# A change to a kernel

A Trainium2 kernel in raw Bass. Each change is traced through the code before it is run; then its result is given, and at the end why.

## The inputs

From the reference program:

~~~python
D_MODEL = 1024
BATCH = 1
SEQ = 512
DEPTH = 2
CTX_LEN = 256
GRID_W = 64
N_EVEN = (DEPTH + 1) // 2
N_ODD = DEPTH // 2
N_MOD = 9
D_FF = 2816
NORM_EPS = 1e-6
NEG_INF = -1e30
ROPE_BASE = 10000.0
NA_HEADS = 8
NA_HD = 64
NA_WIN_H = 8
NA_WIN_W = 16
NA_QB_W = 16
NA_KB_W = NA_QB_W + NA_WIN_W
NA_PROJ = 3 * NA_HEADS * NA_HD
DN_HEADS = 4
DN_DK = 128
DN_DV = 128
DN_CONV = 5
DN_CHUNK = 64
DN_QKV = DN_HEADS * (2 * DN_DK + DN_DV)
DN_PROJ = DN_QKV + DN_HEADS * DN_DV + 4 * DN_HEADS
EVEN_PROJ = NA_PROJ + DN_PROJ
EVEN_MIX_W = NA_HEADS * NA_HD + DN_HEADS * DN_DV
SWA_HEADS = 16
SWA_KV_HEADS = 4
SWA_HD = 64
SWA_WINDOW = 128
SWA_BLOCK = 128
ODD_PROJ = (SWA_HEADS + 2 * SWA_KV_HEADS) * SWA_HD
ODD_MIX_W = SWA_HEADS * SWA_HD
kernel_name = "hybrid_na_deltanet_swa_prefix_dit"
_drawn_inputs = setup_inputs
def setup_inputs(seed: int = 0) -> dict:
    key = jax.random.key(seed)
    ks = jax.random.split(key, 20)
    f32 = jnp.float32
    def nrm(k, shape, fan_in, gain=1.0):
        return jax.random.normal(k, shape, f32) * (gain * fan_in ** -0.5)
    dt = jnp.exp(jax.random.uniform(ks[14], (N_EVEN, 2, DN_HEADS), f32, math.log(1e-3), math.log(1e-1)))
    return {
        "x": jax.random.normal(ks[0], (BATCH, SEQ, D_MODEL), f32),
        "c": jax.random.normal(ks[1], (BATCH, D_MODEL), f32),
        "ctx": jax.random.normal(ks[2], (BATCH, CTX_LEN, D_MODEL), f32),
        "c_ctx": jax.random.normal(ks[3], (D_MODEL,), f32),
        "ada_w": nrm(ks[4], (DEPTH, D_MODEL, N_MOD * D_MODEL), D_MODEL, 0.5),
        "ada_b": 0.02 * jax.random.normal(ks[5], (DEPTH, N_MOD * D_MODEL), f32),
        "norm_g": 1.0 + 0.02 * jax.random.normal(ks[6], (DEPTH, 3, D_MODEL), f32),
        "ffn_w_up": nrm(ks[7], (DEPTH, 2, D_MODEL, 2 * D_FF), D_MODEL),
        "ffn_w_down": nrm(ks[8], (DEPTH, 2, D_FF, D_MODEL), D_FF),
        "even_w_in": nrm(ks[9], (N_EVEN, D_MODEL, EVEN_PROJ), D_MODEL),
        "even_w_out": nrm(ks[10], (N_EVEN, EVEN_MIX_W, D_MODEL), EVEN_MIX_W),
        "na_rpb": 0.1 * jax.random.normal(ks[11], (N_EVEN, NA_HEADS, 2 * NA_WIN_H - 1, 2 * NA_WIN_W - 1), f32),
        "dn_conv_w": nrm(ks[12], (N_EVEN, DN_CONV, DN_QKV), DN_CONV),
        "dn_a_log": jnp.log(jax.random.uniform(ks[13], (N_EVEN, 2, DN_HEADS), f32, 1.0, 16.0)),
        "dn_dt_bias": dt + jnp.log(-jnp.expm1(-dt)),
        "dn_norm_w": 1.0 + 0.02 * jax.random.normal(ks[15], (N_EVEN, DN_DV), f32),
        "odd_w_in": nrm(ks[16], (N_ODD, D_MODEL, ODD_PROJ), D_MODEL),
        "odd_w_out": nrm(ks[17], (N_ODD, ODD_MIX_W, D_MODEL), ODD_MIX_W),
        "swa_sink": jax.random.normal(ks[18], (N_ODD, SWA_HEADS), f32),
        "final_norm_g": 1.0 + 0.02 * jax.random.normal(ks[19], (D_MODEL,), f32),
    }
def setup_inputs(seed=0):
    import zlib
    import numpy as np
    out = dict(_drawn_inputs(seed))
    spreads = {}
    factors = {'norm_g': 7.243,
     'na_rpb': 23.609,
     'dn_norm_w': 8.0,
     'swa_sink': 8.0,
     'final_norm_g': 8.127}
    for name, (base, spread) in spreads.items():
        noise = np.random.default_rng([zlib.crc32(name.encode()), seed]).standard_normal(out[name].shape)
        drawn = base * np.exp(spread * noise) if base else spread * noise
        out[name] = __import__('jax').numpy.asarray(drawn.astype(out[name].dtype))
    for name, factor in factors.items():
        out[name] = (out[name] * factor).astype(out[name].dtype)
    return out
~~~

## The kernel

This version passes the check below. Parts that the changes do not touch are left out, as marked.

~~~python
import numpy as np
import concourse.bass as bass
from concourse import mybir
from contextlib import ExitStack
D = 1024
T_LAT, T_CTX = 512, 256
T = T_LAT + T_CTX
P = 128
KD = D // P
DEPTH = 2
N_MOD = 9
D_FF = 2816
# ... lines 13 to 17 left out
HD = 64
GRID_W, ROWS = 64, T_LAT // 64
NA_PROJ = 3 * NA_HEADS * HD
DN_QKV = DN_HEADS * 3 * P
CONV = 5
RAW_SLOTS, SPLIT_SLOTS = 4, 3
ADA_BUFS = 3
ADA_FIRST = KD
ADA_LAG = 4
# ... lines 27 to 33 stand in the diff
TU = T + 2
AT = 512 - TU // 2 + 1
U_CTX, U_LAT = 1, 1 + T_CTX
def segments(layer, f):
    return [LAT] if (layer, f) == (DEPTH - 1, 1) else [LAT, CTX]
def ffn_products(layer, f):
    items = []
    j = 0
    for part, n in enumerate(PARTS):
# ... lines 43 to 82 left out
def attention_products(units):
    items = []
    for k in range(len(units) + PT_LAG):
        late = units[k - PT_LAG:k - PT_LAG + 1] if k >= PT_LAG else []
        items += [("PT", u) for u in late]
        items += [("S", u) for u in units[k:k + 1]]
        items += [("O", u) for u in late]
# ... lines 90 to 95 stand in the diff
    return u % (4 if u < 24 else 2) == (3 if u < 24 else 1)
def even_products():
    s = [("proj", 0, w, i) for w in ("dq", "dk", "dv") for i in range(4)] + [("proj", 0, "ab", 0)]
# ... lines 99 to 101 left out
    for i, x in enumerate([("proj", 0, w, i) for w in ("nq", "nk", "nv") for i in range(4)]):
        s += [x] + norms[i:i + 1] + ([("cum",)] if x == ("proj", 0, "nv", 2) else [])
    both = lambda kind, *r: [(kind, r[0], d, *r[1:]) for d in range(2)]
# ... lines 105 to 148 left out
def build(nc, a, out, items):
# ... lines 150 to 154 left out
    number = {x: i for i, x in enumerate(items)}
    plan = ada_plan(items)
    ada_order = ada_chunks(0, [0]) + [c for i in sorted(plan) for c in plan[i]]
    ada_no = {c: n for n, c in enumerate(ada_order)}
    term_no = {c[:2]: n for n, c in enumerate([c for c in ada_order[ADA_FIRST:] if c[2] == KD - 1])}
    on_dve = lambda n: 2 * n
    norm_no = {x: i for i, x in enumerate([x for x in items if x[0] == "norm"])}
    glu_no = {x[1:]: i for i, x in enumerate([x for x in items if x[0] == "up"])}
    no = {kind: {x: i for i, x in enumerate([x for x in items if x[0] == kind])} for kind in {x[0] for x in items}}
# ... lines 164 to 170 stand in the diff
    residuals = []
    for x in items:
        if x[0] in RESIDUAL:
            residuals.append(x)
        elif x[0] == "norm" and residuals:
            for i, y in enumerate(residuals[-KD:]):
# ... lines 177 to 187 left out
    with ExitStack() as ctx:
        def sb(name, shape, dt=f32):
            return ctx.enter_context(nc.sbuf_tensor(name, shape, dt))
# ... lines 191 to 196 left out
        ada_w = [sb(f"ada_w{i}", [P, D]) for i in range(ADA_BUFS)]
        cb = sb("cb", [P, 2, D])
        ada_b = sb("ada_b", [P, DEPTH, N_MOD, KD])
        norm_g = sb("norm_g", [P, DEPTH * 3 + 1, KD])
        mod = sb("mod", [P, DEPTH, N_MOD, KD, 2])
        mean_w = sb("mean_w", [P, P])
        ones_w = sb("ones_w", [P, P])
        ident = sb("ident", [P, P])
        eps = sb("eps", [P, 1])
# ... lines 206 to 212 stand in the diff
        rstd = sb("rstd", [P, TU])
        oss = sb("oss", [P, STEPS, 4])
        sink8 = sb("sink8", [P, 16])
        rpb_s = sb("rpb_s", [P, 63])
        smx, snb, sden, srec = (sb(n, [P, 56, 2]) for n in ("smx", "snb", "sden", "srec"))
        def region(name):
            guard = ExitStack()
            return guard, lambda n, shape, dt=f32: guard.enter_context(nc.sbuf_tensor(n, shape, dt))
        guard_u, ub = region("u")
        uh = ub("uh", [P, KD, TU], f32r)
        ul = ub("ul", [P, KD, TU], f32r)
        guard, tb = region("start")
        scale_w = [tb(f"scale_w{i}", [P, D]) for i in range(KD)]
        ada_start = [tb(f"ada_start{i}", [P, D]) for i in range(ADA_FIRST)]
        guard.close()
# ... lines 228 to 236 stand in the diff
        o_acc = db("o_acc", [P, STEPS, 4 * P])
        masks = db("masks", [P, 8, P])
        couple = db("couple", [P, LEVELS - 2, HALF])
# ... lines 240 to 245 left out
        guard.close()
        guard, nb = region("neighbourhood")
        nqk = nb("nqk", [P, 2, 4, T])
# ... lines 249 to 255 stand in the diff
        guard.close()
        guard_u.close()
        guard, ob = region("windowed")
        sq_q = ob("sq_q", [P, KD, T_LAT])
        sw_k, sw_vt = ob("sw_k", [P, 2, T]), ob("sw_vt", [P, STEPS, 2 * P])
        guard_r, rb = region("rotary")
        sw_v = rb("sw_v", [P, 2, T])
        rope_c, rope_s = rb("rope_c", [P, T_LAT]), rb("rope_s", [P, T_LAT])
# ... lines 264 to 270 stand in the diff
        guard, wb = region("deltanet work")
        dE, dEM, dEQ, dA, dAT, dQS = ([wb(f"{n}{i}", [P, 4, P]) for i in range(4)] for n in ("dE", "dEM", "dEQ", "dA", "dAT", "dQS"))
        guard.close()
# ... lines 274 to 277 left out
        zt = [t[:, 0:4 * P] for t in (std, sumsq, sq[0], sq[1])]
# ... lines 279 to 285 left out
        bias = [ada_w[i][:, :].rearrange("p (a k) -> p a k", a=2) for i in range(3)]
# ... lines 287 to 295 left out
        psum = ctx.enter_context(nc.psum_tensor("psum", [P, 4096], f32))
# ... lines 297 to 309 left out
        product_done = sem("product_done")
# ... lines 311 to 323 left out
        (o_summed, o_std, o_inv, o_normed, dny_read, dny_hi, dny_lo) = (sem("dn_" + n) for n in
            "o_summed o_std o_inv o_normed y_read y_hi y_lo".split())
# ... lines 326 to 328 left out
        masks_loaded, table_made, bias_made, nv_loaded, nqk_loaded, m8_loaded, rope_loaded = (sem(n) for n in
            "masks_loaded table_made bias_made nv_loaded nqk_loaded m8_loaded rope_loaded".split())
        bias_loaded = [sem(f"bias_loaded{i}") for i in range(3)]
        rpb_loaded, rpb_scaled, rpb_stored, bias_masked, bias_zeroed = (sem(n) for n in
            "rpb_loaded rpb_scaled rpb_stored bias_masked bias_zeroed".split())
# ... lines 334 to 342 stand in the diff
        def work(x):
            return 2 * (x[1] % 2) + x[2]
        def group(x):
# ... lines 346 to 352 left out
        def released(x):
# ... lines 354 to 364 left out
                return [(r_ready, group(x) - 1), (qs_ready, group(x) - 1)]
            if kind == "S":
                return [(max_done, 2 * x[1] + 2)]
# ... lines 368 to 374 stand in the diff
                return [(rows_ready, 1)]
            if kind == "dnT":
                return [(at_ready, 2 * n), (qk_ready, n)]
            return [({"norm": std_ready, "l2": l2_std,
                      "cum": cum_read, "dnA": lmat_done, "dnN": n_ready, "dnY": y_ready, "dnX": x_ready, "dnV": kd_ready,
                      "dnU": vn_ready, "dnO": o_ready, "dny": dny_read, "vt": v_read, "rope": rope_done, "abt": ab_read}[kind], n)]
# ... lines 381 to 408 left out
        tenants, before = {}, {}
# ... lines 410 to 419 left out
        def banks_of(x):
            return psum[:, 512 * place[x][0]:512 * sum(place[x])]
# ... lines 422 to 491 left out
        def width(u):
            return P * len(attention(u, 0)[2])
        def scores(x, a_):
            pair = banks_of(x)
            return pair[:, 1024 * a_:1024 * a_ + width(x[1])] if x[1] >= 24 else pair[:, 512 * a_:512 * a_ + width(x[1])]
        def prob(u, a_):
            return prob_e[u % PROBS][:, a_, 0:width(u)] if u < 24 else prob_o[u % PROBS][:, a_, 1:1 + width(u)]
        def added(u, a_):
            if u < 16:
                return bias[u % 3][:, a_, :]
            if u < 24:
                return bias[0][:, 0, 2 * P:4 * P]
# ... lines 504 to 511 stand in the diff
        def group_bank(x):
            u = x[1]
            return banks_of(x) if u < 24 else banks_of(x)[:, 256 * (u % 4 // 2):256 * (u % 4 // 2) + 256]
# ... lines 515 to 570 left out
        def _(sp):
# ... lines 572 to 637 left out
            for x in items:
# ... lines 639 to 710 left out
                if x[0] == "S" and 1 <= x[1] < 14:
                    sp.wait_ge(max_done, 2 * x[1])
# ... lines 713 to 725 left out
        def _(pool):
            nc.gpsimd.memset(eps[:, :], EPS).then_inc(eps_set, 1)
            nc.gpsimd.memset(rstd[:, 0:1], 1.0).then_inc(ones_set, 1)
            nc.gpsimd.memset(rstd[:, TU - 1:TU], 1.0).then_inc(ones_set, 1)
            done = [FUSED]
            def split_up_to(n_slots):
                while done[0] < min(n_slots, len(slots)):
                    n = done[0]
                    _, k, w = slots[n]
                    pool.wait_ge(lo_split, n)
                    pool.wait_ge(hi_split, n + 1)
# ... lines 737 to 745 stand in the diff
                    pool.wait_ge(rpb_loaded, 16)
                    nc.gpsimd.tensor_scalar(rpb_s[0:120, :], rpb_s[0:120, :], float(HD) ** 0.5, 1.0, ALU.mult, ALU.mult) \
                        .then_inc(rpb_scaled, 1)
                if x[0] == "dnA":
# ... lines 750 to 753 left out
                    nc.gpsimd.tensor_tensor(below_tile(x[1], d), decay_tile(x[1], d), over_heads(STRICT[d]), ALU.mult).then_inc(em_ready, 1)
# ... lines 755 to 757 left out
                elif x[0] == "dnT":
                    d, n, b = x[2], group(x), work(x)
                    pool.wait_ge(a_ready, n + 1)
                    nc.gpsimd.tensor_tensor(dX[b][:, :, :], dA[b][:, :, :], over_heads(LEVEL[d]), ALU.mult).then_inc(x1_ready, 1)
                    pool.wait_ge(at_ready, 2 * n + 1)
                    pool.wait_ge(eq_ready, n + 1)
                    nc.gpsimd.tensor_tensor(dY[b][:, :, :], dAT[b][:, :, :], over_heads(LEVEL[1 - d]), ALU.mult).then_inc(y1_ready, 1)
                elif x[0] == "proj" and x[1] == 0:
# ... lines 766 to 777 left out
                    if n == 13:
# ... lines 779 to 781 left out
                        for i in range(3):
                            nc.gpsimd.memset(bias[i][:, :, 2 * P:4 * P], 0.0).then_inc(bias_zeroed, 1)
                if x[0] == "S":
                    u = x[1]
                    if u >= 24:
                        if u == 24:
                            pool.wait_ge(sink_scaled, 1)
                            pool.wait_ge(rope_done, 10)
                            pool.wait_ge(v_read, 7)
                        if u >= 24 + PROBS:
# ... lines 792 to 801 stand in the diff
            def split_up_to(n_slots):
                while done[0] < min(n_slots, len(slots)):
                    n = done[0]
# ... lines 805 to 808 left out
                    nc.scalar.activation(wh[n % SPLIT_SLOTS][:, 0:k * w], raw[n % RAW_SLOTS][:, 0:k * w],
                                         ACT.Copy).then_inc(hi_split, 1)
                    done[0] += 1
            def square(m, i):
                k = KD * m + i
                if k >= 2:
# ... lines 815 to 823 stand in the diff
                        act.wait_ge(o_summed, j)
                    for hd in range(4):
                        ins = nc.scalar.activation(o_square[hd], o_acc[:, DNY[j], P * hd:P * hd + P], ACT.Square,
                                                   accum_out=oss[:, j, hd:hd + 1])
                    ins.then_inc(o_summed, 1)
            def o_roots(first, last):
                act.wait_ge(o_summed, last)
                nc.scalar.activation(oss[:, first:last, :], oss[:, first:last, :], ACT.Sqrt, bias=eps[:, :],
                                     scale=1.0 / P).then_inc(o_std, 1)
            def decay_factor(st, d):
# ... lines 834 to 837 left out
                nc.scalar.activation(t, t, ACT.Exp, scale=-1.0).then_inc(decay_ready, 1)
            def y_high(x):
                u = x[1]
                act.wait_ge(product_done, number[x] + 1)
                dst, src = y_target(uh if u < 24 else ah, u), y_source(group_bank(x), u)
                for k in range(dst.shape[1]):
                    ins = nc.scalar.activation(dst[:, k], src[:, k], ACT.Copy)
                ins.then_inc(y_hi, 1)
# ... lines 846 to 849 left out
            def late_high(x, q):
# ... lines 851 to 858 left out
                for v, (lo, hi) in enumerate((LAT, CTX)):
                    ins = nc.scalar.activation(high[:, q, u_cols(lo, hi)], h[:, q, lo:hi], ACT.Copy,
                                               scale=mod[:, m // 3, 3 * (m % 3) + 1, q, v:v + 1])
# ... lines 862 to 866 left out
            def finish_product(x):
# ... lines 868 to 924 left out
                elif x[2] == "v":
                    for (lo, hi), t, b in parts:
                        ins = nc.scalar.activation(sw_v[:, x[3], lo:hi], t, ACT.Identity, bias=b)
                    ins.then_inc(odd_read, 1)
                else:
                    r = rope_no(x)
                    if r >= 2:
                        act.wait_ge(rope_done, r - 1)
# ... lines 933 to 937 left out
                    nc.scalar.activation(to, t, ACT.Identity, bias=b).then_inc(odd_read, 1)
            def gates():
# ... lines 940 to 942 left out
                nc.scalar.activation(sp_e[:, :, :], sp_a[:, :, :], ACT.Exp, scale=-1.0).then_inc(gate_chain, 1)
                nc.scalar.activation(ea[:, :], rows[:, 0:8], ACT.Exp).then_inc(gate_chain, 1)
                act.wait_ge(gate_chain, 3)
                nc.scalar.activation(sp_a[:, :, :], sp_e[:, :, :], ACT.Ln, bias=1.0).then_inc(gate_chain, 1)
# ... lines 947 to 966 left out
            for x in items:
                i = number[x]
                split_up_to(sum(number[y] <= i + 2 for y, _, _ in slots))
                if x[0] == "norm":
# ... lines 971 to 975 left out
                    if x == final:
                        nc.scalar.activation(std[:, 0:T_LAT // P], banks_of(x).rearrange("p (t c) -> p t c", c=512)[:, :, 0], ACT.Sqrt,
                                             bias=eps[:, :]).then_inc(std_ready, 1)
                        continue
                    nc.scalar.activation(std[:, 0:last], banks_of(x)[:, 0:last], ACT.Sqrt,
                                         bias=eps[:, :]).then_inc(std_ready, 1)
# ... lines 982 to 990 left out
                elif x[0] == "l2":
# ... lines 992 to 995 left out
                    nc.scalar.activation(l2_root, banks_of(x)[:, 0:T], ACT.Sqrt, bias=eps[:, :]).then_inc(l2_std, 1)
                elif x[0] == "cum":
                    act.wait_ge(product_done, i + 1)
                    nc.scalar.activation(eg[:, :, :], banks_of(x)[:, 0:48].rearrange("p (t c) -> p t c", c=8), ACT.Exp)
                    nc.scalar.activation(egl[:, :, :], banks_of(x)[:, 48:96].rearrange("p (t c) -> p t c", c=8),
                                         ACT.Exp).then_inc(cum_read, 1)
                    act.wait_ge(cum_scaled, 2)
                    nc.scalar.activation(kdec[:, :, :], kdec[:, :, :], ACT.Exp).then_inc(cum_scaled, 1)
                elif x[0] == "dnA" and x[1] == 0:
                    decay_factor(0, x[2])
                elif x[0] == "dnT":
                    act.wait_ge(product_done, i + 1)
                    nc.scalar.activation(dAT[work(x)][:, :, :], pair4(banks_of(x), 0), ACT.Copy).then_inc(at_ready, 1)
# ... lines 1009 to 1012 left out
                elif x[0] == "dnY":
                    d, k, b = x[2], x[3], work(x)
                    act.wait_ge(product_done, i + 1)
                    if k < LEVELS - 1:
                        nc.scalar.activation(dY[b][:, :, :], pair4(banks_of(x), 0), ACT.Copy).then_inc(y_ready, 1)
                    else:
                        nc.scalar.activation(dY[b][even_part[d], :, odd_part[d]], quarter(x)[even_part[d]], ACT.Copy).then_inc(y_ready, 1)
                elif x[0] == "dnK":
                    d, tile, b = x[2], SCAN[x[2]][x[1]], work(x)
                    act.wait_ge(product_done, i + 1)
                    for hd in range(4):
                        ins = nc.scalar.activation(dQS[b][:, hd, :], pair4(banks_of(x), 1)[:, hd, :], ACT.Copy,
                                                   scale=eg[:, tile, 4 * d + hd:4 * d + hd + 1])
                    ins.then_inc(qs_ready, 1)
                elif x[0] == "dnU":
                    act.wait_ge(product_done, i + 1)
                    nc.scalar.activation(dVn[work(x)][:, :, :], pair4(banks_of(x), 0), ACT.Copy).then_inc(vn_ready, 1)
                elif x[0] == "vt":
                    act.wait_ge(product_done, i + 1)
                    if x[1] == 0:
# ... lines 1033 to 1035 left out
                        w = 512 * (tiles.stop - tiles.start)
                        nc.scalar.activation(v_tile[:, tiles, :].rearrange("p c f -> p (c f)"), banks_of(x)[:, 0:w], ACT.Copy).then_inc(v_read, 1)
                    else:
                        nc.scalar.activation(sw_vt[:, 3 * x[2]:3 * x[2] + 3, :].rearrange("p c f -> p (c f)"),
# ... lines 1040 to 1068 stand in the diff
                    act.wait_ge(convolved, 12)
                    if j >= 2:
                        act.wait_ge(product_done, number[l2_items[j - 2]] + 1)
                    nc.scalar.activation(l2_sq[j % 2], dqkv[:, j // 4, j % 4, :], ACT.Square).then_inc(l2_squared, 1)
# ... lines 1073 to 1086 left out
                if x in dny_split_at:
# ... lines 1088 to 1090 left out
                    nc.scalar.activation(uh[:, 4:8, u_tile(DNY[j])], y_tile(DNY[j]), ACT.Copy).then_inc(dny_hi, 1)
# ... lines 1092 to 1100 left out
        def _(dve):
            def add_square(m, i):
                k = KD * m + i
                dve.wait_ge(squared, k + 1)
                if i == 0:
                    w = segs_of(norm_items[m])[-1][1]
                    nc.vector.tensor_copy(sumsq[:, 0:w], sq[0][:, 0:w]).then_inc(sq_summed, 1)
                else:
                    dve.wait_ge(sq_summed, k)
                    w = segs_of(norm_items[m])[-1][1]
                    nc.vector.tensor_tensor(sumsq[:, 0:w], sumsq[:, 0:w], sq[i % 2][:, 0:w], ALU.add).then_inc(sq_summed, 1)
# ... lines 1112 to 1131 left out
            def scale_product(x):
# ... lines 1133 to 1135 left out
                if x[0] == "proj" and late_proj[x[1]].index(x) >= 2:
# ... lines 1137 to 1143 left out
                    else:
                        dve.wait_ge(odd_read, odd_no[y] + 1)
                rows_ = slice(0, 16 if x[2] == "ab" else P)
                t, bank = out_tile(x)[rows_], banks_of(x)[rows_]
                if lat_only(x):
                    nc.vector.tensor_tensor(t[:, 0:T_LAT + 2], bank[:, U_LAT - 1:TU], rstd[rows_, U_LAT - 1:TU], ALU.mult).then_inc(scaled, 1)
                else:
                    nc.vector.tensor_tensor(t[:, :], bank[:, AT:AT + TU], rstd[rows_, :], ALU.mult).then_inc(scaled, 1)
# ... lines 1152 to 1186 left out
            def gates():
# ... lines 1188 to 1191 left out
                nc.vector.scalar_tensor_tensor(out=decay[:, :, :], in0=decay[:, :, :], scalar=-1.0,
                                               in1=ea[:, :].unsqueeze(1).to_broadcast([P, STEPS, 8]),
                                               op0=ALU.mult, op1=ALU.mult).then_inc(gates_ready, 1)
            def start_gains(k):
                dve.wait_ge(start_product_done, k + 1)
                nc.vector.tensor_scalar(mod[:, 0, 1, k, :], start_bank(k), scale_one[:, k:k + 1], norm_g[:, 0, k:k + 1],
                                        ALU.add, ALU.mult).then_inc(start_gain, 1)
# ... lines 1199 to 1211 left out
            def o_norms(first, last):
                for j in range(first, last):
                    oa = o_acc[:, DNY[j], :].rearrange("p (h e) -> p h e", e=P)
                    nc.vector.tensor_tensor(oa, oa, oss[:, j, :].unsqueeze(2).to_broadcast([P, 4, P]), ALU.mult).then_inc(o_normed, 1)
            def y_low(j):
                dve.wait_ge(dny_hi, j + 1)
                nc.vector.tensor_tensor(ul[:, 4:8, u_tile(DNY[j])], y_tile(DNY[j]), uh[:, 4:8, u_tile(DNY[j])].bitcast(f32),
                                        ALU.subtract).then_inc(dny_lo, 1)
# ... lines 1220 to 1278 left out
            def ada_chunk(c, between=None):
# ... lines 1280 to 1287 left out
                for v in range(2):
# ... lines 1289 to 1292 left out
                    nc.vector.scalar_tensor_tensor(out=product[:, :], in0=w[:, :], scalar=1.0, in1=cb[:, v, :],
                                                   op0=ALU.mult, op1=ALU.mult,
                                                   accum_out=mod[:, layer, t, j, v:v + 1]).then_inc(ada_summed, 1)
            def inverse(u):
                dve.wait_ge(exp_done, 2 * u + 2)
                nc.vector.reciprocal(srec[:, u, :], sden[:, u, :]).then_inc(inv_done, 1)
            def ada_term(layer, t):
# ... lines 1300 to 1305 left out
                if t % 3 == 1:
                    nc.vector.scalar_tensor_tensor(out=dst, in0=dst, scalar=1.0, in1=spread_out(norm_g[:, 3 * layer + t // 3, :]),
                                                   op0=ALU.add, op1=ALU.mult).then_inc(mod_ready, 1)
                else:
                    nc.vector.tensor_scalar(dst, dst, 1.0 if t in (0, 3, 5, 6) else 0.5, None, ALU.mult).then_inc(mod_ready, 1)
# ... lines 1311 to 1329 left out
            for x in items:
# ... lines 1331 to 1345 left out
                elif x[0] == "spread":
                    dve.wait_ge(product_done, i + 1)
                    dve.wait_ge(lo_split, len(slots))
                    for k in range(KD):
                        nc.vector.scalar_tensor_tensor(out=y_out[k], in0=h[:, k, 0:T_LAT], scalar=norm_g[:, 3 * DEPTH, k:k + 1],
                                                       in1=banks_of(x)[:, 0:T_LAT], op0=ALU.mult, op1=ALU.mult).then_inc(out_ready, 1)
# ... lines 1352 to 1363 left out
                elif x[0] == "l2":
# ... lines 1365 to 1371 left out
                    nc.vector.scalar_tensor_tensor(out=qk, in0=l2_inverse, scalar=float(P) ** -0.5 if j < 4 else 1.0, in1=qk,
                                                   op0=ALU.mult, op1=ALU.mult).then_inc(l2_done, 1)
                elif x[0] == "cum":
# ... lines 1375 to 1379 left out
                    nc.vector.scalar_tensor_tensor(out=nbe[:, :, :], in0=beta[:, :, :], scalar=-1.0, in1=eg[:, :, :],
                                                   op0=ALU.mult, op1=ALU.mult).then_inc(cum_read, 1)
# ... lines 1382 to 1390 left out
                elif x[0] == "dnT":
# ... lines 1392 to 1394 left out
                    nc.vector.tensor_tensor(dQK[b][:, :, :], pair4(banks_of(x), 1), query_tile(x[1], d), ALU.mult).then_inc(qk_ready, 1)
                elif x[0] == "dnN":
# ... lines 1397 to 1399 left out
                    if k == 1:
                        nc.vector.tensor_tensor(rotated(dN[b][:, :, :], 2), pair4(banks_of(x), 0).rearrange("p h (g l) -> p h g l", l=8),
                                                over_heads(LEVEL[d] + 1).rearrange("p h (g l) -> p h g l", l=8), ALU.mult).then_inc(n_ready, 1)
                    elif k < LEVELS - 1:
                        if k == 2 and x[1] == 0:
                            dve.wait_ge(rotate_loaded, 32)
                        nc.vector.tensor_tensor(dNI[d][o].rearrange("p h (b x r) -> p h b x r", b=2, x=2)[:, :, :, d],
                                                quarter(x)[o].rearrange("p h (r b) -> p h b r", b=2),
                                                couple[o, k - 2, :].rearrange("p (b r) -> p b r", b=2).unsqueeze(1)
                                                .to_broadcast([HALF, 4, 2, HALF // 2]), ALU.mult).then_inc(n_ready, 1)
                    else:
                        nc.vector.tensor_scalar(dN[b][o, :, e], quarter(x)[o], -1.0, None, ALU.mult).then_inc(n_ready, 1)
# ... lines 1412 to 1415 left out
                elif x[0] == "dnV":
                    d, tile, b = x[2], SCAN[x[2]][x[1]], work(x)
                    dve.wait_ge(product_done, i + 1)
                    nc.vector.tensor_tensor(dVb[b][:, :, :], pair4(banks_of(x), 0), per_head(beta, tile, d), ALU.mult).then_inc(vb_ready, 1)
                    if x[1] < LAST:
                        dve.wait_ge(cum_scaled, 3)
                        nc.vector.tensor_tensor(dKd[b][:, :, :], pair4(banks_of(x), 1), per_head(kdec, tile, d),
                                                ALU.mult).then_inc(kd_ready, 1)
# ... lines 1424 to 1435 left out
                elif x[0] == "dny":
# ... lines 1437 to 1439 left out
                    nc.vector.scalar_tensor_tensor(out=y_tile(t), in0=pair4(banks_of(x), 0), scalar=dn_w[:, :],
                                                   in1=zt[j % len(zt)].rearrange("p (k q) -> p k q", q=P),
                                                   op0=ALU.mult, op1=ALU.mult).then_inc(dny_read, 1)
                elif x[0] == "rope":
# ... lines 1444 to 1449 left out
                    nc.vector.tensor_tensor(dst, banks_of(x)[:, 0:T_LAT], rope_s[:, :], ALU.mult).then_inc(rope_mul, 1)
                    nc.vector.tensor_tensor(xr, xr, rope_c[:, :], ALU.mult).then_inc(rope_mul, 1)
                    dve.wait_ge(rope_mul, 2 * r + 2)
# ... lines 1453 to 1460 stand in the diff
                    if u < 16:
                        dve.wait_ge(bias_loaded[u % 3], 16 * (u // 3 + 1))
                    if u == 24:
                        dve.wait_ge(wmask_loaded, 48)
                        nc.vector.tensor_scalar(sink8[:, :], rows[:, 24:40], float(HD) ** 0.5, None, ALU.mult).then_inc(sink_scaled, 1)
                        dve.wait_ge(sink_scaled, 1)
                    for a_ in range(2):
                        col = 2 * tile_of(u) + a_
                        nc.vector.tensor_tensor_reduce(out=prob(u, a_), in0=scores(x, a_), in1=added(u, a_), scale=1.0,
                                                       scalar=-3.0e38 if u < 24 else sink8[:, col:col + 1], op0=ALU.add, op1=ALU.max,
# ... lines 1471 to 1487 stand in the diff
                    high, low = (uh, ul) if u < 24 else (ah, al)
                    dst, src, hi = y_target(low, u), y_source(group_bank(x), u), y_target(high, u)
                    for k in range(dst.shape[1]):
                        ins = nc.vector.tensor_tensor(dst[:, k], src[:, k], hi[:, k].bitcast(f32), ALU.subtract)
                    ins.then_inc(y_lo, 1)
# ... lines 1493 to 1528 left out
        def _(pe):
# ... lines 1530 to 1558 left out
            for x in items:
# ... lines 1560 to 1612 left out
                elif x in slot_of:
# ... lines 1614 to 1622 left out
                    if x[0] == "out" and x[2] == 0:
                        pe.wait_ge(y_lo, 6 if x[1] == 0 else 22)
                        pe.wait_ge(dny_lo, STEPS)
# ... lines 1626 to 1667 left out
                elif x[0] == "dnN":
# ... lines 1669 to 1672 left out
                    else:
                        pe.wait_ge(x_ready, no["dnX"][("dnX", x[1], d, k - 1)] + 1)
# ... lines 1675 to 1683 left out
                elif x[0] == "dnY":
                    d, k, n, b = x[2], x[3], group(x), work(x)
                    pe.wait_ge(n_ready, no["dnN"][("dnN",) + x[1:]] + 1)
# ... lines 1687 to 1698 left out
                elif x[0] == "dnX":
                    b = work(x)
                    pe.wait_ge(y_ready, no["dnY"][("dnY",) + x[1:]] + 1)
# ... lines 1702 to 1718 left out
                elif x[0] == "dnU":
# ... lines 1720 to 1723 left out
                    pe.wait_ge(y_ready, no["dnY"][("dnY", x[1], d, LEVELS - 1)] + 1)
# ... lines 1725 to 1744 left out
                elif x[0] == "vt":
# ... lines 1746 to 1752 left out
                    else:
                        pe.wait_ge(odd_read, odd_no[("proj", 1, "v", 1)] + 1)
# ... lines 1755 to 1760 left out
                elif x[0] == "rope":
                    r = x[1]
                    pe.wait_ge(odd_read, odd_no[rope_items[r]] + 1)
# ... lines 1764 to 1766 left out
                elif x[0] == "S":
# ... lines 1768 to 1770 left out
                    if u == 24:
                        pe.wait_ge(rope_done, 10)
                    heads = [attention(u, a_) for a_ in range(2)]
                    for part in range(len(heads[0][1])):
                        for a_ in range(2):
                            col, n, k = heads[a_][1][part]
                            ins = nc.tensor.matmul(scores(x, a_)[:, col:col + n], heads[a_][0], k, start=True, stop=True)
                    ins.then_inc(product_done, 1)
                elif x[0] == "PT":
                    u, n = x[1], width(x[1]) // P
                    for a_, normed_by in ((0, p0_normed), (1, p1_normed)):
                        pe.wait_ge(normed_by, u + 1)
# ... lines 1783 to 1788 stand in the diff
                    for signal in released(("PT", u)):
                        pe.wait_ge(*signal)
                    pe.wait_ge(v_read, 7 if u >= 24 else 5)
                    values = [attention(u, a_)[2] for a_ in range(2)]
                    n = len(values[0])
                    for c in range(n):
                        for a_ in range(2):
                            ins = nc.tensor.matmul(out_bank(x)[HD * a_:HD * a_ + HD, :], values[a_][c], probT(u)[:, n * a_ + c, :],
# ... lines 1797 to 1885 left out
    items = schedule()
# ... lines 1887 to 1894 left out
~~~

## The check

Each version is built for the chip and then run in the instruction-level simulator with its race detector on. The run must end, and the outputs must be finite and agree with the reference within bounds. A version can fail by a data race, a semaphore race, a deadlock, NaN or inf, wrong values, a read of memory that it has not written, or a refusal by the build. The simulator fills memory that was never written with NaN and refuses most reads of bytes that still belong to an earlier tile.

## Change 1, to the kernel above

~~~diff
--- before.py
+++ after.py
@@ -27,7 +27,7 @@
 RAW_LEAD = 2
 FUSED = 3
 NEG = -1e30
-PT_LAG = 2
+PT_LAG = 3
 PROBS = PT_LAG + 1
 V_TILES = 9
 LATE_NORMS = (0, 1, 2, 3, 4, 5)
@@ -90,6 +90,10 @@
     return items
 def group_of(u):
     return u // 4 if u < 24 else 6 + (u - 24) // 2
+def first_unit(u):
+    return 0 if u < 24 else 24
+def last_unit(u):
+    return 23 if u < 24 else 55
 def first_of_group(u):
     return u % (4 if u < 24 else 2) == 0
 def last_of_group(u):
@@ -164,7 +168,6 @@
     conv_no = {x: i for i, x in enumerate([x for x in items if x[0] == "proj" and x[2] in ("dq", "dk", "dv")])}
     stage_no = {x: i for i, x in enumerate([x for x in items if x[0] == "proj" and x[2] in ("z", "nq", "nk", "nv")])}
     odd_no = {x: i for i, x in enumerate([x for x in items if x[0] == "proj" and x[1] == 1])}
-    pt_act_no = {x: i + 1 for i, x in enumerate([x for x in items if x[0] == "PT" and not 16 <= x[1] < 24])}
     proj_order = [x for x in items if x[0] == "proj" and x[1] == 0]
     res_no = {x: i for i, x in enumerate([x for x in items if x[0] in RESIDUAL])}
     squares = {}
@@ -206,7 +209,8 @@
         rows = sb("rows", [P, 40])
         conv_w = sb("conv_w", [P, 12, CONV])
         dn_w = sb("dn_w", [P, 1])
-        sq = [sb(f"sq{i}", [P, TU]) for i in range(2)]
+        sq_both = sb("sq", [P, 2 * TU])
+        sq = [sq_both[:, TU * i:TU * i + TU] for i in range(2)]
         c_cols, scale_one = sb("c_cols", [P, KD, 2]), sb("scale_one", [P, KD])
         sumsq = sb("sumsq", [P, T])
         std = sb("std", [P, T])
@@ -228,9 +232,12 @@
         guard, fb = region("ffn")
         ah = fb("ah", [P, KD, TU], f32r)
         al = fb("al", [P, KD, TU], f32r)
-        sg = [fb(f"sg{i}", [P, TU]) for i in range(2)]
-        af = [fb(f"af{i}", [P, TU]) for i in range(2)]
         ada_product = fb("ada_product", [P, D])
+        guard_g, gb = region("gates")
+        sg = [gb(f"sg{i}", [P, TU]) for i in range(2)]
+        af = [gb(f"af{i}", [P, TU]) for i in range(2)]
+        guard_g.close()
+        last_prob_o = fb("last_prob_o", [P, 2, 5 * P + 2])
         guard.close()
         guard, db = region("deltanet")
         dqkv = db("dqkv", [P, 3, DN_HEADS, T])
@@ -249,7 +256,8 @@
         guard_v, vb = region("neighbourhood values")
         nv = vb("nv", [P, 4, T])
         guard_v.close()
-        prob_e = [nb(f"prob_e{i}", [P, 2, 4 * P]) for i in range(PROBS)]
+        prob_e = [nb(f"prob_e{i}", [P, 2, 4 * P]) for i in range(PROBS - 1)]
+        prob_e += [sq_both[:, 0:2 * 4 * P].rearrange("p (a k) -> p a k", a=2)]
         nb("o_acc_unread", [P, 4, 4 * P])
         probT_e = nb("probT_e", [P, 8, P])
         v_tile = nb("v_tile", [P, V_TILES, 4 * P])
@@ -264,7 +272,7 @@
         rope_x = [rb(f"rope_x{i}", [P, T_LAT]) for i in range(2)]
         rope_p = rb("rope_p", [P, P])
         guard_r.close()
-        prob_o = [ob(f"prob_o{i}", [P, 2, 5 * P + 2]) for i in range(PROBS)]
+        prob_o = [ob(f"prob_o{i}", [P, 2, 5 * P + 2]) for i in range(PROBS - 1)] + [last_prob_o]
         probT_o = ob("probT_o", [P, 10, P])
         guard.close()
         start_product = ada_w[2]
@@ -334,9 +342,9 @@
         raw_bias_loaded = [sem(f"raw_bias_loaded{i}") for i in range(2)]
         bias_stored = [sem(f"bias_stored{i}") for i in range(2)]
         sink_scaled, sink_set, wmask_loaded = sem("sink_scaled"), sem("sink_set"), sem("wmask_loaded")
-        (max_done, neg_max, exp_done, p0_normed, p1_normed, pt_act, pt_dve, inv_done, y_hi, y_lo, v_read, odd_read, rope_mul,
+        (max_done, neg_max, exp_done, p0_normed, p1_normed, pt_first, pt_act, pt_dve, inv_done, y_hi, y_lo, v_read, odd_read, rope_mul,
          rope_done) = (sem("at_" + n) for n in
-            "max_done neg_max exp_done p0_normed p1_normed pt_act pt_dve inv_done y_hi y_lo v_read odd_read rope_mul rope_done".split())
+            "max_done neg_max exp_done p0_normed p1_normed pt_first pt_act pt_dve inv_done y_hi y_lo v_read odd_read rope_mul rope_done".split())
         abs_done = sem("dn_abs_done")
         spilled_by = [sem(f"spilled_by{i}") for i in range(2)]
         out_ready, out_stored = sem("out_ready"), sem("out_stored")
@@ -368,7 +376,7 @@
             if kind == "O":
                 return [(y_lo, group_of(x[1]) + 1)]
             if kind == "PT":
-                return [(pt_dve, n)] + ([(pt_act, pt_act_no[x])] if x in pt_act_no else [])
+                return [(pt_dve, n), (pt_act, n)]
             if kind == "cum":
                 return [(cum_read, 2)]
             if kind == "rows":
@@ -504,8 +512,8 @@
             return wmask[[0, 1, 1, 2][(u - 24) // KD]]
         def probT(u):
             return (probT_e if u < 24 else probT_o)[:, 0:2 * width(u) // P, :]
-        def dve_tiles(u):
-            return 8 if width(u) == 5 * P else 4
+        def head_tiles(u):
+            return width(u) // P
         def out_bank(x):
             u = x[1]
             return banks_of(x)[:, P * (u % 4):P * (u % 4) + P]
@@ -737,9 +745,10 @@
                     nc.gpsimd.tensor_tensor(wl[n % SPLIT_SLOTS][:, 0:k * w], raw[n % RAW_SLOTS][:, 0:k * w],
                                             wh[n % SPLIT_SLOTS][:, 0:k * w].bitcast(f32), ALU.subtract).then_inc(lo_split, 1)
                     done[0] += 1
-            def norm_second(u):
+            def norm_heads(u):
                 pool.wait_ge(inv_done, u + 1)
-                nc.gpsimd.tensor_scalar(prob(u, 1), prob(u, 1), srec[:, u, 1:2], 1.0, ALU.mult, ALU.mult).then_inc(p1_normed, 1)
+                for a_, normed in ((0, p0_normed), (1, p1_normed)):
+                    nc.gpsimd.tensor_scalar(prob(u, a_), prob(u, a_), srec[:, u, a_:a_ + 1], 1.0, ALU.mult, ALU.mult).then_inc(normed, 1)
             for x in items:
                 split_up_to(sum(number[y] <= number[x] + 2 for y, _, _ in slots))
                 if x == ("norm", 0):
@@ -792,10 +801,10 @@
                             pool.wait_ge(exp_done, 2 * (u - PROBS) + 2)
                         t = tile_of(u)
                         nc.gpsimd.tensor_copy(prob_o[u % PROBS][:, :, 0:1], sink8[:, 2 * t:2 * t + 2].unsqueeze(2)).then_inc(sink_set, 1)
-                    if u not in (0, 24):
-                        norm_second(u - 1)
-                elif x[0] == "PT" and x[1] in (22, 54):
-                    norm_second(x[1] + 1)
+                    if u != first_unit(u):
+                        norm_heads(u - 1)
+                elif x[0] == "PT" and x[1] == last_unit(x[1]) + 1 - PT_LAG:
+                    norm_heads(last_unit(x[1]))
         @block.scalar
         def _(act):
             done = [0]
@@ -815,9 +824,10 @@
                     act.wait_ge(sq_summed, k - 1)
                 w = segs_of(norm_items[m])[-1][1]
                 nc.scalar.activation(sq[i % 2][:, 0:w], h[:, i, 0:w], ACT.Square).then_inc(squared, 1)
-            def norm_first(u):
-                act.wait_ge(inv_done, u + 1)
-                nc.scalar.activation(prob(u, 0), prob(u, 0), ACT.Copy, scale=srec[:, u, 0:1]).then_inc(p0_normed, 1)
+            def exponential(u, a_):
+                p = prob(u, a_) if u < 24 else prob_o[u % PROBS][:, a_, 0:width(u) + 1]
+                nc.scalar.activation(p, p, ACT.Exp, bias=snb[:, u, a_:a_ + 1], scale=float(HD) ** -0.5,
+                                     accum_out=sden[:, u, a_:a_ + 1]).then_inc(exp_done, 1)
             def o_squares(first, last):
                 for j in range(first, last):
                     if j:
@@ -1040,29 +1050,25 @@
                                              banks_of(x)[:, 0:6 * P], ACT.Copy).then_inc(v_read, 1)
                 elif x[0] == "S":
                     u = x[1]
-                    if u not in (0, 24):
-                        norm_first(u - 1)
-                    if u not in (0, 1, 24, 25) and last_of_group(u - 2):
-                        y_high(("O", u - 2))
+                    if u - PT_LAG >= first_unit(u) and last_of_group(u - PT_LAG):
+                        y_high(("O", u - PT_LAG))
                     act.wait_ge(neg_max, u + 1)
                     if u >= 24:
                         act.wait_ge(sink_set, u - 23)
-                    for a_ in range(2):
-                        p = prob(u, a_) if u < 24 else prob_o[u % PROBS][:, a_, 0:width(u) + 1]
-                        nc.scalar.activation(p, p, ACT.Exp, bias=snb[:, u, a_:a_ + 1], scale=float(HD) ** -0.5,
-                                             accum_out=sden[:, u, a_:a_ + 1]).then_inc(exp_done, 1)
+                    exponential(u, 0)
+                    if u + 1 < first_unit(u) + PT_LAG:
+                        exponential(u, 1)
                 elif x[0] == "PT":
                     u = x[1]
-                    if x in pt_act_no:
-                        act.wait_ge(product_done, i + 1)
-                        if u == 0:
-                            act.wait_ge(dny_lo, 2)
-                        lo, hi = dve_tiles(u), 2 * width(u) // P
-                        nc.scalar.activation(probT(u)[:, lo:hi, :], banks_of(x)[:, lo * P:hi * P].rearrange("p (c q) -> p c q", q=P),
-                                             ACT.Copy).then_inc(pt_act, 1)
-                    if u in (22, 54):
-                        norm_first(u + 1)
-                elif x in (("O", 23), ("O", 55)):
+                    n = head_tiles(u)
+                    act.wait_ge(product_done, i + 1)
+                    if u == 0:
+                        act.wait_ge(dny_lo, 2)
+                    nc.scalar.activation(probT(u)[:, n:2 * n, :], banks_of(x)[:, n * P:2 * n * P].rearrange("p (c q) -> p c q", q=P),
+                                         ACT.Copy).then_inc(pt_act, 1)
+                    if u + PT_LAG - 1 <= last_unit(u):
+                        exponential(u + PT_LAG - 1, 1)
+                elif x[0] == "O" and last_of_group(x[1]) and x[1] + PT_LAG > last_unit(x[1]):
                     y_high(x)
                 if x[0] in ("proj", "l2") and l2_after(x) is not None:
                     j = l2_after(x)
@@ -1453,8 +1459,6 @@
                     nc.vector.tensor_tensor(dst, dst, xr, ALU.add).then_inc(rope_done, 1)
                 elif x[0] == "S":
                     u = x[1]
-                    if u not in (0, 24):
-                        inverse(u - 1)
                     dve.wait_ge(product_done, i + 1)
                     if u == 0:
                         dve.wait_ge(bias_zeroed, 3)
@@ -1471,17 +1475,19 @@
                                                        accum_out=smx[:, u, a_:a_ + 1]).then_inc(max_done, 1)
                     dve.wait_ge(max_done, 2 * u + 2)
                     nc.vector.tensor_scalar(snb[:, u, :], smx[:, u, :], -float(HD) ** -0.5, None, ALU.mult).then_inc(neg_max, 1)
+                    if u != first_unit(u):
+                        inverse(u - 1)
                 elif x[0] == "PT":
                     u = x[1]
                     if u == 0:
                         y_low(dny_low_at[x])
                         dve.wait_ge(dny_lo, 2)
-                    dve.wait_ge(product_done, i + 1)
-                    n = dve_tiles(u)
+                    dve.wait_ge(pt_first, no["PT"][x] + 1)
+                    n = head_tiles(u)
                     nc.vector.tensor_copy(probT(u)[:, 0:n, :], banks_of(x)[:, 0:n * P].rearrange("p (c q) -> p c q", q=P)) \
                         .then_inc(pt_dve, 1)
-                    if u in (22, 54):
-                        inverse(u + 1)
+                    if u == last_unit(u) + 1 - PT_LAG:
+                        inverse(last_unit(u))
                 elif x[0] == "O" and last_of_group(x[1]):
                     u = x[1]
                     dve.wait_ge(y_hi, group_of(u) + 1)
@@ -1783,6 +1789,8 @@
                         for c in range(n):
                             ins = nc.tensor.transpose(pair[:, P * (n * a_ + c):P * (n * a_ + c + 1)],
                                                       prob(u, a_)[:, P * c:P * c + P], ident[:, :])
+                        if a_ == 0:
+                            ins.then_inc(pt_first, 1)
                     ins.then_inc(product_done, 1)
                 elif x[0] == "O":
                     u = x[1]
~~~

### Trace

1. The hunks, in order.
- `PT_LAG` 2 to 3, so `PROBS` becomes 4; `first_unit`, `last_unit` added; `pt_act_no` removed.
- `sq[0]`, `sq[1]` become halves of `sq_both`, 2 × 770 columns.
- `sg`, `af` move into a region that is closed before `last_prob_o` [P, 2, 642] is allocated.
- `prob_e[3]` is `sq_both[:, 0:1024]`; `prob_o[3]` is `last_prob_o`.
- New semaphore `pt_first`; `released` for PT gives `(pt_dve, n), (pt_act, n)`.
- `head_tiles(u)` replaces `dve_tiles(u)`.
- Pool: `norm_heads` normalises both heads.
- ACT: `norm_first` removed, `exponential(u, 1)` deferred to a PT item, a copy for every PT, `y_high` moved.
- DVE: `inverse(u - 1)` moved behind `snb`; the PT copy waits on `pt_first`.
- PE: `pt_first` incremented after head 0's transposes.

2. Item order. With lag 3, step k of `attention_products` gives PT(k-3), S(k), O(k-3): S0, S1, S2, PT0, S3, O0, PT1, S4, O1, and at the end PT20, S23, O20, PT21, O21, PT22, O22, PT23, O23.

3. Does `exp_done` still count two per unit in order? At S0 and S1 the test `u + 1 < 3` holds, so both heads run; S2 runs head 0 only. PT0 runs `exponential(2, 1)`, S3 runs (3, 0), PT1 runs (3, 1). PT21 runs (23, 1); PT22 fails `24 <= 23`. The value `2u + 2` is reached by (u, 1), which is what `inverse(u)` waits for. Both heads of u come after `act.wait_ge(neg_max, u + 1)`.

4. Is there a cycle? DVE runs max0, max1, inverse0, max2, inverse1, copy PT0, max3, inverse2. `inverse(2)` needs (2, 1), which ACT issues after its PT0 copy. That copy needs PE's PT0, which needs `p0_normed` and `p1_normed` at 1, from `norm_heads(0)` at Pool's S1, which needs only inverse0. In the tail `inverse(23)` and `norm_heads(23)` both sit at PT21 (`23 + 1 - 3`), and (23, 1) follows ACT's PT21 copy; PT21 needs only unit 21 normalised. `y_high`: groups ending at 3 to 19 run at S6 to S22, group 23 at O23 (`26 > 23`); in the odd layer 51 runs at S54, and 53 and 55 at their O items. S55 tests 52, which is not last of a group. Each group is covered once. The tenant waits of lines 381 to 419 are left out; the printed waits close no cycle.

5. Reuse of `prob(u)` with four slots. DVE's write at S(u) reuses the slot of u-4. It waits `product_done, i + 1`, and PT(u-4) precedes S(u) in PE's items, so the transposes have finished. Pool's write of column 0 keeps `exp_done, 2 * (u - PROBS) + 2`, which covers the Exp that touched that column. That ordering closes it.

6. Aliases. `prob_e[3]` is first written at S3 over `sq[0]` and the first 254 columns of `sq[1]`, which are also `zt[2]` and `zt[3]`, read by DVE in `dny`. The position of the `dny` items relative to S3 is in lines left out. `last_prob_o` takes 2 × 642 × 4 = 5136 bytes at the start of the freed 4 × 3080 = 12320 bytes, and its first writes are at S27, behind the waits at S24. `prob_o` in the windowed region stays at three tiles, so space does not grow there.

7. The new PSUM read under `pt_first`. PE writes transpose c of head `a_` to `pair[:, P * (n * a_ + c) : ...]`. The source `prob` is fp32, so a bank holds 512 columns, four tiles. DVE's copy previously waited for `product_done, i + 1`, the end of both heads. It now waits only for `pt_first`, the end of head 0, and reads columns 0 to `n * P`. Question: do head 1's writes stay out of the banks that DVE reads?
- Units 0 to 15: `added` is `bias[u % 3][:, a_, :]`, 512 wide, so n = 4. DVE reads 0:512, bank 0; head 1 goes to 512:1024, bank 1; ACT reads bank 1 after `product_done`. Disjoint.
- Units 16 to 23: `added` is `bias[0][:, 0, 2 * P:4 * P]`, 256 wide, so n = 2. This agrees with the old code: `dve_tiles` gave 4 = 2n and ACT skipped these units. Now DVE reads 0:256 while PE writes head 1 to 256:512, the same bank, all 128 partitions.

8. Does anything order DVE's copy at PT16 against PE's head 1? PE waits only `p1_normed, 17` before those transposes. Pool increments it straight after `p0_normed`, with no wait on DVE. DVE waits `pt_first, 17`. No semaphore joins the copy and the head-1 writes in either direction. The Trainium skill, page "PSUM — Partial Sum Buffer", states that two engines on one bank and quadrant collide even at disjoint columns, that reads against reads count, and that guarding has to go by bank and not by address. A TensorE write and a VectorE read meet here in one bank with nothing between them.

9. A second pair in the same bank. ACT's new copy at PT16 reads 256:512 after `product_done`; DVE's read of 0:256 is tied to it by no wait. ACT's preceding waits are `neg_max, 19` at S18, and DVE's copy for PT16 comes after its S18 work, so this gives no order. That is a ScalarE read against a VectorE read in one bank. The old split 4 or 8 tiles fell on bank edges and avoided both pairs.

10. Odd units with width 640, n = 5. DVE reads 0:640, banks 0 and 1; head 1 and ACT's read cover 640:1280, banks 1 and 2. Bank 1 is shared in the same way. These come later than unit 16.

11. Remaining places. `released(("PT", u))` now uses n for `pt_act`; ACT increments once per PT, as DVE does for `pt_dve`, so the counts match. PE's O waits on both, so `probT` is complete before it is read. The next writes of `probT`: ACT waits for `product_done` of PT(u+1) and DVE for `pt_first`, both behind O(u) in PE's order, where matmuls complete in program order per the Trainium skill, page "TensorE: Matmul & The Clock Gate". Pool's operands `prob` and `srec` are in SBUF and legal; its two instructions touch different bytes, and each semaphore has one incrementing engine.

12. Weighing. The counts, the tail and the printed waits hold. The unordered same-bank accesses of steps 8 and 9 follow from printed lines, exist on every schedule, and are first met at PT16, repeating through PT23 and in the 640-wide units. The aliases of step 6 depend on unseen lines and rank below. The forecast is a data race by PSUM bank conflict between DVE's early copy and the head-1 transposes or ACT's copy.

Verdict before the run: it fails with a data race (chance of passing: 14 in 100).

### Result

The version failed with a data race.

~~~text
PsumBankConflict: PSUM bank conflict (core 0): DVE READ(psum) and the earlier PE WRITE(psum) both use PSUM bank 4, partitions 0-31, and nothing orders them: the earlier instruction is PE instruction #6316 and engine DVE is only synchronized with PE instructions through #6314.
Prior Instruction I-17543 :  PE Matmult out=[dt.float32@psum_set+2432:[[4096, 128], [1, 128]]] in=[dt.float32@ident_set:[[128, 128], [1, 128]], dt.float32@prob_e0_set+640:[[1024, 128], [1, 128]]] start_tensor_calc=True stop_tensor_calc=True is_transpose=True tile_size=(128, 128) tile_position=(0, 0)  update:S[product_done]++1
Current Instruction I-7825 : DVE TensorCopy wait:S[at_pt_first]>=17 out=[dt.float32@probT_e_set:[[1024, 128], [1, 256]]] in=[dt.float32@psum_set+2048:[[4096, 128], [1, 256]]]  update:S[at_pt_dve]++1
~~~

## Trying a fix

Steps 7 and 8 found it: DVE I-7825 waits `at_pt_first` >= 17, PT16, and reads columns from byte 2048, bank 4, while PE I-17543 writes head 1 at byte 2432. Steps 9 and 10 give the sibling pairs; DVE needs the full product, ACT needs `pt_dve`, where `n % 4`.

~~~diff
--- before.py
+++ after.py
@@ -1063,4 +1063,6 @@
                     n = head_tiles(u)
                     act.wait_ge(product_done, i + 1)
+                    if n % 4:
+                        act.wait_ge(pt_dve, no["PT"][x] + 1)
                     if u == 0:
                         act.wait_ge(dny_lo, 2)
@@ -1483,5 +1485,8 @@
                         y_low(dny_low_at[x])
                         dve.wait_ge(dny_lo, 2)
-                    dve.wait_ge(pt_first, no["PT"][x] + 1)
+                    if head_tiles(u) % 4:
+                        dve.wait_ge(product_done, i + 1)
+                    else:
+                        dve.wait_ge(pt_first, no["PT"][x] + 1)
                     n = head_tiles(u)
                     nc.vector.tensor_copy(probT(u)[:, 0:n, :], banks_of(x)[:, 0:n * P].rearrange("p (c q) -> p c q", q=P)) \
~~~

Where heads share a bank, PE finishes, then DVE reads, then ACT; four-tile heads keep the early copy. The new ACT wait closes no printed cycle: before its PT(u) copy DVE needs `inverse(u + 1)`, whose exponential ACT issued at PT(u-1), or earlier for the first units. Counts and space stay unchanged. The remaining risk is a fault the first run never reached, such as `last_prob_o` from S27 or an unseen bank tenancy in the windowed layer. Chance of passing: 82 in 100.

The patched version passed the check.

The run confirms the added order at the shared banks, in the simulator only, since the patched version was not run on a chip. One unit in the first try is wrong: "from byte 2048" and "at byte 2432" are fp32 columns, and 2048 / 512 gives bank 4. The patch cures the fault. It gives up the early DVE copy, and the overlap of DVE's and ACT's copies, for heads of two or five tiles. The two waits were not tested apart.

## Why change 1 failed

The rule that decides the case is from the Trainium skill, page "PSUM — Partial Sum Buffer": two engines must not use one bank and quadrant at once, even at different addresses. Before the change, `dve.wait_ge(product_done, i + 1)` protected DVE's copy from PE's transposes.

A chip would be harmed too: where the accesses overlap in time, it raises `PSUM_COLLISION` and the read mostly returns wrong data.

The trace in hindsight. Steps 7 and 8 decided it, with n = 2 at PT16.

Step 9 is false in saying the old split "avoided both pairs". The split separated only ACT from DVE; the wait on `product_done` kept DVE behind PE.

The ACT pair of step 9 and the conflicts of step 10 were not reported, since the run stopped at DVE's copy in PT16. The patched version orders them: where a head's tiles are no multiple of four, DVE waits for `product_done` and ACT then waits for `pt_dve`.

Steps 4 (tenant waits), 6 (position of `dny`) and 11 (the value of `n` in `released`) rested on left-out lines. The patched version keeps the lag, the aliases and those counts, which clears all three for the simulator only.

To carry over. When a PSUM reader is released early, by a semaphore raised partway through a group of TensorE writes, compute for every width whether the release point and the split between readers fall on a 512-column fp32 bank edge. Disjoint columns inside one bank and quadrant do not separate two engines; where the edge is missed, a wait has to.
